# A change to a kernel

A Trainium2 kernel in raw Bass. Each change is traced through the code before it is run; then its result is given, and at the end why.

## The inputs

From the reference program:

~~~python
D_MODEL = 1024
BATCH = 1
SEQ = 512
DEPTH = 1
HEAD_DIM = 64
H_NSA = 4
H_DIL = 6
H_SB = 6
DIL_PAIRS = ((128, 1), (512, 4), (2048, 16))
N_DIL_GROUPS = len(DIL_PAIRS)
H_PER_DIL = H_DIL // N_DIL_GROUPS
CMP_LEN = 32
CMP_STRIDE = 16
CMP_HIDDEN = 128
SEL_BLOCK = 64
SEL_TOPK = 16
WIN_NSA = 512
Q_BLOCK = 128
D_FF = 4 * D_MODEL
N_SOFTMAX_HEADS = H_NSA + H_DIL
RMS_EPS = 1e-6
NEG_INF = -1e30
FORCE_BONUS = 1e4
NSA_Q_W = H_NSA * HEAD_DIM
NSA_KV_W = 6 * HEAD_DIM
NSA_GATE_W = 3 * H_NSA
DIL_W = 3 * H_DIL * HEAD_DIM
SB_W = 3 * H_SB * HEAD_DIM
D_PROJ = NSA_Q_W + NSA_KV_W + NSA_GATE_W + DIL_W + SB_W
PROJ_SPLITS = (NSA_Q_W, NSA_Q_W + NSA_KV_W, NSA_Q_W + NSA_KV_W + NSA_GATE_W,
               NSA_Q_W + NSA_KV_W + NSA_GATE_W + DIL_W)
D_CAT = (H_NSA + H_PER_DIL + H_SB) * HEAD_DIM
DEPTH_2 = 2
CHUNK = 64
N_MIXERS = 2
RWKV_HEAD = 64
RWKV_HEADS = D_MODEL // RWKV_HEAD
DECAY_LORA = 64
AAA_LORA = 64
MV_LORA = 32
GATE_LORA = 160
GN_EPS = 64e-5
CONV_WIDTH = 31
def setup_inputs(seed=0):
    out = dict(first_inputs(seed))
    for name, value in second_inputs(seed + 1).items():
        if name != "x":
            out[name + "_2"] = value
    return out
def setup_inputs(seed=0):
    import zlib
    import numpy as np
    out = dict(_drawn_inputs(seed))
    spreads = {}
    factors = {'norm_mix': 3.493,
     'qk_gain_nsa': 8.0,
     'qk_gain_dil': 8.0,
     'cmp_pe': 2.995,
     'mem_norm_g_2': 8.0,
     'norm_xattn_g_2': 8.0,
     'rwkv_w1_2': 3.434,
     'rwkv_w2_2': 3.43,
     'rwkv_ln_g_2': 3.316,
     'rwkv_ln_b_2': 8.0,
     'conv_b_in_2': 7.59,
     'conv_dw_b_2': 4.285,
     'conv_ln_g_2': 2.875,
     'conv_ln_b_2': 8.0,
     'conv_b_out_2': 5.16}
    for name, (base, spread) in spreads.items():
        noise = np.random.default_rng([zlib.crc32(name.encode()), seed]).standard_normal(out[name].shape)
        drawn = base * np.exp(spread * noise) if base else spread * noise
        out[name] = jnp.asarray(drawn.astype(out[name].dtype))
    for name, factor in factors.items():
        out[name] = (out[name] * factor).astype(out[name].dtype)
    return out
~~~

## The kernel

This version passes the check below. Parts that the changes do not touch are left out, as marked.

~~~python
from contextlib import ExitStack
import numpy as np
import concourse.bass as bass
from concourse import mybir
F32 = mybir.dt.float32
F32R = mybir.dt.float32r
ACT = mybir.ActivationFunctionType
ALU = mybir.AluOpType
AX = mybir.AxisListType
P = 128
T = 512
D = 1024
KD = D // P
HD = 64
NB = T // P
MEM = 256
RING = 4
# ... lines 18 to 22 left out
T_Q, T_CMP, T_KSEL, T_KWIN, T_V, T_DQ, T_DK, T_DV, T_SQ, T_SK, T_SV = 0, 2, 3, 4, 5, 6, 9, 12, 15, 18, 21
# ... lines 24 to 28 left out
FFN_PARTS = (12, 10)
# ... lines 30 to 36 left out
VEC = {}
# ... lines 38 to 42 left out
HEAD_TILES = 10
# ... lines 44 to 55 left out
class Signal:
    def __init__(self, nc, name):
        self.sem = nc.alloc_semaphore(name)
        self.base = 0
    def __call__(self, n):
        return self.base + n
class Mark:
    def __init__(self, signal):
        self.sem, self.base = signal.sem, signal.base
    def __call__(self, n):
        return self.base + n
class Arena:
    def __init__(self, k, start):
        self.k, self.at = k, start
    def tile(self, name, *shape, dtype=F32):
        self.k.tiles += 1
        t = self.k.nc.alloc_sbuf_tensor_at(f"{name}_{self.k.tiles}", [P, *shape], dtype, offset=self.at)
        self.at += 4 * int(np.prod(shape))
        return t
    def split(self, name, *shape):
        return Halves(self.tile(f"{name}_hi", *shape, dtype=F32R), self.tile(f"{name}_lo", *shape, dtype=F32R))
class Core:
    def __init__(self, nc):
        self.nc = nc
        self.signals, self.spare = {}, []
        self.tiles = 0
        self.chunk = 0
        self.first = self.limit = 0
    def tile(self, name, shape, dtype):
        self.tiles += 1
        return self.nc.sbuf_tensor(f"{name}_{self.tiles}", shape, dtype)
# ... lines 87 to 92 left out
    def marks(self, *names):
        self.sig(*names)
        out = [Mark(self.signals[n]) for n in names]
        return out if len(out) > 1 else out[0]
    def advance(self, count, *names):
        for n in names:
            self.signals[n].base += count
# ... lines 100 to 113 left out
class Split:
    def __init__(self, stack, k, name, *shape):
        self.hi = stack.enter_context(k.tile(f"{name}_hi", [P, *shape], F32R))
        self.lo = stack.enter_context(k.tile(f"{name}_lo", [P, *shape], F32R))
class Halves:
    def __init__(self, hi, lo):
        self.hi, self.lo = hi, lo
def as_float(t):
    return t.bitcast(F32)
class Start:
    EPS = [1e-6, 64e-6, 64e-5, 1e-5, 1.0]
    WARM = 1
    def __init__(self, k, a, hs, st):
# ... lines 127 to 133 left out
        self.gain, self.vecs, self.consts, self.made = k.marks("gain_landed", "vecs_landed", "consts_landed", "made")
        self.table, self.warmed = k.marks("copy_table", "array_warm")
        k.advance(1, "copy_table", "array_warm")
        self.marks = k.marks("squared", "squares_added", "ahead_hi", "ahead_lo")
        self.free, self.used, self.hi, self.lo = k.sig("bank_free", "chunk_used", "weights_hi", "weights_lo")
        self.hi, self.lo = k.marks("weights_hi", "weights_lo")
        self.slots = k.slots()
        self.handed = self.marks[3]
# ... lines 142 to 166 left out
        sq, ac, hi, lo = self.marks
# ... lines 168 to 178 left out
        sq, ac, hi, lo = self.marks
# ... lines 180 to 197 left out
    def vector(self, v):
        k = self.k
        sq, ac, hi, lo = self.marks
# ... lines 201 to 206 left out
        def split(n):
            v.wait_ge(self.hi.sem, self.hi(n + 1))
            v.tensor_tensor(k.w.lo[:, n, :], k.raw[:, n, :], as_float(k.w.hi[:, n, :]), ALU.subtract).then_inc(self.lo.sem, 1)
        split(0)
        v.wait_ge(self.gain.sem, self.gain(16))
# ... lines 212 to 229 left out
def open_ring(k, arena, n_chunks):
    rests = Arena(k, arena.at)
    k.raw, k.w = arena.tile("raw", RING, 1024), Halves(arena.tile("w_hi", RING, 1024, dtype=F32R), None)
    k.w.lo = rests.tile("w_lo", RING, 1024, dtype=F32R)
# ... lines 234 to 239 left out
    used = stage.marks[0]
# ... lines 241 to 244 left out
def passes(e, n, first, last):
# ... lines 246 to 249 left out
        yield a
    elif b > a:
        with e.Fori(a, b) as i:
            yield i
# ... lines 254 to 260 stand in the diff
        self.prev, self.fill, self.middle = prev, fill, middle
        self.released = k.marks("inputs_released") if release else None
        if release:
            k.advance(kt - 1, "inputs_released")
        self.m_tiles = m_tiles
        self.marks = k.marks("chunk_used", "bank_free", "weights_hi", "weights_lo", "fed")
        self.norm_marks = k.marks("summed", "root", "inverse", "squares_added")
        self.kt, self.per, self.packed = kt, -(-kt // 8), packed
        self.n_groups, N = m_tiles // 4, m_tiles * kt // 8 if packed else m_tiles * self.per
        assert not packed or (unroll and m_tiles * kt % 8 == 0)
        self.chunk, self.c0 = k.chunk, k.chunk - k.first
# ... lines 272 to 275 left out
        self.raw, self.w, self.slots = k.raw, k.w, k.slots()
        k.chunk += N
        k.advance(N, "chunk_used", "weights_hi", "weights_lo")
        k.advance(m_tiles, "bank_free")
# ... lines 280 to 286 left out
    def sync(self, sp):
        used, free, hi_r, lo_r, fed = self.marks
        lead = self.lead
        def load(i, j):
            if lead == RING:
                sp.wait_ge(used.sem, used(i * RING + (j + 1)))
            else:
                sp.wait_ge(lo_r.sem, lo_r(i * RING + (j + 1 + AHEAD)))
# ... lines 295 to 298 left out
            sp.dma_start(self.raw[:, s, :], source).then_inc(self.slots[s].sem, 16)
# ... lines 300 to 305 left out
    def tensor(self, pe):
        k, src, kt, per, width = self.k, self.src, self.kt, self.per, self.width
        used, free, hi_r, lo_r, fed = self.marks
# ... lines 309 to 319 left out
        if self.prev is not None:
            pe.wait_ge(free.sem, free(RING - self.prev))
# ... lines 322 to 332 left out
        for i in range(self.n_groups) if by_tile else passes(
# ... lines 334 to 336 left out
            if first_group and self.feed is not None:
                assert per == 1
                for q in range(kt):
                    pe.wait_ge(fed.sem, fed(q + 1))
                    for j in range(4):
                        if q == 0:
                            pe.wait_ge(lo_r.sem, lo_r(j + 1))
                            pe.wait_ge(free.sem, free(j + 1))
                        mm = sums(k.ps[:, self.bank + j, 0:width], j, q, 0, q == 0, q == kt - 1)
                        if q == kt - 1:
                            mm.then_inc(used.sem, 1)
                continue
# ... lines 349 to 354 stand in the diff
                    n = j * per + c
                    pe.wait_ge(lo_r.sem, lo_r(i * (4 * per) + (n + 1)))
                    for q in range(min(kt - 8 * c, 8)):
                        if first_group and j == 0 and self.ready is not None:
                            pe.wait_ge(self.ready.sem, self.ready(8 * c + q + 1))
                        mm = sums(k.ps[:, self.bank + j, 0:width], n, q, c, c == 0 and q == 0, 8 * c + q == kt - 1)
                        if self.released is not None and i == self.n_groups - 1 and j == 3 and q < kt - 1:
                            mm.then_inc(self.released.sem, 1)
                        if self.middle is not None:
                            self.middle(pe, 4 * i + j, q)
                    mm.then_inc(used.sem, 1)
                if self.fill is not None:
                    self.fill(pe, 4 * i + j)
                if self.norm and first_group and j == self.norm_at:
# ... lines 369 to 374 stand in the diff
        kt, src, width, early = self.kt, self.src, self.width, self.early
        used, lo_r = self.marks[0], self.marks[3]
        for q in range(first, last):
            at = m * kt + q
            if m < 2 and early:
                at = early * m + q if q < early else early + kt * m + q - early * m
            n, place = divmod(at, 8)
            if place == 0 or q == first:
                pe.wait_ge(lo_r.sem, lo_r(n + 1))
            if m == 0 and self.ready is not None:
                pe.wait_ge(self.ready.sem, self.ready(q + 1))
# ... lines 386 to 394 left out
    def split_hi(self, e, i, n):
        used, free, hi_r, lo_r, fed = self.marks
# ... lines 397 to 400 left out
        e.activation(self.w.hi[:, s, :], self.raw[:, s, :], ACT.Copy).then_inc(hi_r.sem, 1)
    def split_lo(self, e, i, n):
        used, free, hi_r, lo_r, fed = self.marks
# ... lines 404 to 406 left out
        e.tensor_tensor(self.w.lo[:, s, 512:1024], self.raw[:, s, 512:1024], as_float(self.w.hi[:, s, 512:1024]), ALU.subtract
                        ).then_inc(lo_r.sem, 1)
    def wait_summed(self, e, m):
        used, through = self.marks[0], self.through(m)
# ... lines 411 to 426 left out
    def scalar(self, e):
        k, per = self.k, self.per
        used, free, hi_r, lo_r, fed = self.marks
# ... lines 430 to 455 left out
    def gpsimd(self, e):
        k, per = self.k, self.per
        used, free, hi_r, lo_r, fed = self.marks
# ... lines 459 to 517 left out
    used, free = k.marks("chunk_used", "bank_free")
# ... lines 519 to 522 left out
class ClosingTile:
    SIDES = (slice(0, T // 2), slice(T // 2, T))
    BLOCKS = ((0, 1), (2, 3))
    def __init__(self, k, last):
        self.k, self.last = k, last
        self.closing = k.marks("side_product", "side_added", "side_squared", "side_summed", "side_root", "side_inverse", "side_spread")
        k.advance(1, "side_product")
        k.advance(2, "side_added", "side_squared", "side_summed", "side_root", "side_inverse", "side_spread")
        assert last.held == 1 and last.m_tiles == KD and last.bank == 0 and KD * last.kt % 8 == 0
    def side(self, pe, h, after):
        k, last, m = self.k, self.last, KD - 1
        kt, src = last.kt, last.src
        used, lo_r = last.marks[0], last.marks[3]
# ... lines 536 to 564 left out
    def tile(self, pe):
        k, last = self.k, self.last
        pe.wait_ge(last.evicted.sem, last.evicted(KD - 4 + RING))
        self.side(pe, 0, {})
        pe.wait_ge(last.added.sem, last.added(KD - 1))
        for b in range(4):
            pe.matmul(k.ps[:, 4 + b, 0:1], k.squares[:, b * P:(b + 1) * P], k.ones[:, 0:1], start=True, stop=False)
        pe.wait_ge(last.evicted.sem, last.evicted(KD - 1 + RING))
        self.side(pe, 1, {4: lambda pe: self.sums(pe, 0), 8: lambda pe: self.spreads(pe, 0)})
        self.sums(pe, 1)
        self.spreads(pe, 1)
# ... lines 576 to 603 left out
class Scratch:
    def __init__(self, squared, more=None):
        self.slots = [t[:, n, :] for t in (squared, more) if t is not None for n in range(2)]
        self.squared = squared
def residual(k, kt, src, tmp, per=1, bias=None, squares=True, gain=None, feed=None, early=None, bank=0, ready=None, prev=None,
             packed=False, fill=None, closing=False, interleaved=0, successor=None, joined=False):
    used, free, sq, ac = k.marks("chunk_used", "bank_free", "squared", "squares_added")
    hi_r, lo_r = k.marks("ahead_hi", "ahead_lo")
# ... lines 612 to 683 left out
    stage.handed = lo_r
    return stage
class Heads:
    TILES = [(T_Q, 0), (T_KSEL, 2), (T_KWIN, 3), (T_Q + 1, 0), (T_DQ, 4), (T_DK, 5), (T_DQ + 1, 4), (T_DK + 1, 5),
# ... lines 688 to 694 left out
        self.k, self.a, self.pj, self.pr, self.vt, self.kc, self.vc = k, a, pj, pj.pr, pj.vt, kc, vc
# ... lines 696 to 709 left out
        self.raw = start.sq[:, :, :].rearrange("p a t -> p (a t)")[:, 0:32 * N_CMP].rearrange("p (j n) -> p j n", n=N_CMP)
        small = Arena(k, start.sq_at)
        self.hid, self.hid_t, self.tmp = small.tile("chid", 2, 128), small.tile("chidt", 2, 32), small.tile("ck", 4, 32)
# ... lines 713 to 716 left out
        pr, vt = self.pr, self.vt
# ... lines 718 to 722 left out
    def done(self, ins, name, n=1):
# ... lines 724 to 738 left out
        elif n in (7, 8):
            self.pj.wait(v, "z_ready", 16)
        v.wait_ge(self.pj.free.sem, self.pj.free(t + 1 + RING))
        at = self.pr[:, self.TILES[n][0], :].rearrange("p (b t) -> p b t", b=NB)
# ... lines 743 to 746 left out
        kv = self.pr[:, T_CMP, :].rearrange("p (n j) -> p j n", j=16)
        for half in range(2):
# ... lines 749 to 821 left out
        k, tmp = self.k, self.tmp
# ... lines 823 to 825 left out
        tmp = self.tmp
# ... lines 827 to 850 left out
        tile, gain = self.TILES[t]
# ... lines 852 to 860 left out
    def turn(self, pe, i):
        b0 = 5 + i % 3
        if i == 0:
            self.pj.wait(pe, "weights_raw", 4 * self.pj.H)
            pe.wait_ge(self.pj.free.sem, self.pj.free(N_PROJ + RING))
        if i >= 3:
            self.wait(pe, "values_turned_out", i - 2)
        for b in range(NB):
            mm = pe.transpose(self.k.ps[:, b0, b * P:(b + 1) * P], self.pr[:, V_TILES[i], b * P:(b + 1) * P], self.k.ident)
        self.done(mm, "values_turned")
    def turned(self, v, i):
        self.wait(v, "values_turned", i + 1)
        self.done(v.tensor_copy(self.vt[:, :, i, :], self.k.ps[:, 5 + i % 3, :].rearrange("p (b d) -> p b d", b=NB)),
                  "values_turned_out")
class Projection:
# ... lines 876 to 880 left out
    TILES = [T_SV, T_SV + 1, T_SV + 2, T_SQ, T_SK, T_SQ + 1, T_SK + 1, T_SQ + 2, T_SK + 2] + \
        [t for t, _ in Heads.TILES] + [T_CMP, T_V, T_DV, T_DV + 1, T_DV + 2]
    def __init__(self, k, a, st, pr, vt, gates, cat):
        self.k, self.a, self.pr, self.vt, self.gates, self.cat = k, a, pr, vt, gates, cat
        self.sticks = [(h, kb) for h in range(self.H) for kb in (3, 2, 1, 0)]
        tile = lambda name, *shape: st.enter_context(k.tile(name, [P, *shape], F32))
        self.sp, self.at, self.valid = tile("sb_sp", 1280), tile("sb_at", 1280), tile("valid", 1)
        self.parts, self.negs = Split(st, k, "sb_parts", 1280), st.enter_context(k.tile("negs", [P, 2, P], F32R))
        self.used, self.free, self.inverse = k.marks("chunk_used", "bank_free", "inverse")
        self.raw_gates = pr[0:12, T_DV, :]
        self.s = {n: k.marks(n) for n in (
            "valid_loaded", "gate_sums", "gates_made", "gates_masked", "transposed", "transposed_out",
            "z_ready", "softplus_steps", "softplus_log", "softplus_raw", "softplus_ready", "softplus_hi", "softplus_lo",
            "log_weights", "weights_raw", "weights_ready", "negs_made", "sb_out", "sb_out_taken", "sb_out_hi")}
        n = len(self.sticks)
        for names, count in ((("valid_loaded",), 16), (("gate_sums", "gates_masked"), 1), (("gates_made",), 3),
                             (("transposed", "transposed_out"), 3), (("negs_made",), 2),
                             (("z_ready", "softplus_log", "softplus_raw", "softplus_ready", "softplus_hi", "softplus_lo", "log_weights",
                               "weights_raw", "weights_ready"), n), (("softplus_steps",), 2 * n), (("sb_out", "sb_out_taken", "sb_out_hi"), self.H)):
            k.advance(count, *names)
    def linear(self, hs, ready, between):
        return Linear(self.k, N_PROJ, KD, hs, act=self.in_scalar, vector=self.in_vector, pool=self.in_pool,
                      fill=self.in_tensor, unroll=True, norm=True, ready=ready, middle=self.amid, norm_at=1, between=between)
    def wait(self, e, name, n):
        e.wait_ge(self.s[name].sem, self.s[name](n))
    def done(self, ins, name, n=1):
# ... lines 907 to 909 left out
    def in_tensor(self, pe, t):
# ... lines 911 to 1041 left out
    def turn(self, pe, i):
        pe.wait_ge(self.free.sem, self.free(i + 1 + RING))
        for b in range(NB):
            mm = pe.transpose(self.k.ps[:, 5 + i, b * P:(b + 1) * P], self.pr[:, T_SV + i, b * P:(b + 1) * P], self.k.ident)
        self.done(mm, "transposed")
    def turned(self, act, i):
        self.wait(act, "transposed", i + 1)
        self.done(act.activation(self.vt[:, :, 4 + i, :], self.k.ps[:, 5 + i, :].rearrange("p (b d) -> p b d", b=NB), ACT.Copy),
                  "transposed_out")
# ... lines 1051 to 1092 left out
    def values(self, pe, h):
        o = 64 * (h % 2)
        self.wait(pe, "weights_ready", 4 * h + 4)
        for kb in range(4):
            mm = pe.matmul(self.k.ps[o:o + 64, 4, kb * P:T], self.vt[:, kb, 4 + h // 2, o:o + 64],
                           self.cut(self.at, 4 * h + 3 - kb, T - kb * P), start=(kb == 0), stop=(kb == 3),
                           skip_group_check=True)
        self.done(mm, "sb_out")
# ... lines 1101 to 1162 left out
class Softmax:
    NM, L, W, E, NMM, EL = range(6)
    def __init__(self, k, a, pj, heads, start):
        self.k, self.pj, self.heads = k, pj, heads
        self.pr, self.vt, self.cat, self.gates, self.kc, self.vc = pj.pr, pj.vt, pj.cat, pj.gates, heads.kc, heads.vc
        units = []
        for pair in range(2):
            for b, key in ((0, None), (1, T_KSEL), (2, T_KWIN)):
                for half in range(2):
                    units.append((T_Q + pair, half, key, (0, 64 * (b == 2)), 0, SLOPES[6 + 2 * pair + half]))
        for g in range(3):
            for j in range(2):
                units.append((T_DQ + g, j, T_DK + g, (1 + g, 64 * j), 1 + g, SLOPES[2 * g + j]))
        self.units, self.U = units, len(units)
        free = Arena(k, start.hs_at)
        heads.far = free.tile("dist", CST["fan"] - N_KEEP)
        self.dist = heads.far[:, 0:2048].rearrange("p (a t) -> p a t", a=4)
        self.dist_cmp = heads.far[:, 2048:2048 + 128].rearrange("p (a t) -> p a t", a=4)
        self.p_even, self.p_cmp, self.st = free.tile("sm_p", self.U - 4, T - P), free.tile("sm_pc", 2, 4, 32), free.tile("sm_st", 2, 6, 32)
        assert free.at <= start.hs_at + 2 * 4 * KD * T
        self.fourth = pj.sp[:, 0:T].rearrange("p (b t) -> p b t", b=NB)
        self.part = Linear(k, KD, 3, Halves(pj.cat.hi[:, 3:6, :], pj.cat.lo[:, 3:6, :]), packed=True, unroll=True)
# ... lines 1185 to 1204 left out
        bank, c = (0, 1, 2, 3, 0, 1)[u // 8 * 2 + u % 2], u % 8 // 2 * P
# ... lines 1206 to 1209 left out
        k, pr, vt, kc, vc, units = self.k, self.pr, self.vt, self.kc, self.vc, self.units
        U, part, probs, width, between, pt = self.U, self.part, self.probs, self.width, self.between, self.pt
        added, projected = self.part.marks[1], self.pj.free
        sc, bi, scaled, scaled_v, tr = k.sig("scores", "biased", "scaled_by_pool", "scaled_by_vector", "transposed")
# ... lines 1214 to 1239 left out
        def turn(qb, u):
            g = qb * U + u
            w_ = width(u, qb)
            if u % 3 == 2:
                pe.wait_ge(scaled_v.sem, scaled_v(qb * (U // 3) + u // 3 + 1))
            else:
                pe.wait_ge(scaled.sem, scaled(qb * (U - U // 3) + u - u // 3 + 1))
            if g >= 2:
                pe.wait_ge(pt_r.sem, pt_r(g - 1))
            for b in range(-(-w_ // P)):
                r = min(P, w_ - b * P)
                mm = pe.transpose(k.ps[0:r, 4 + g % 2, b * P:(b + 1) * P], probs(qb, u)[:, b * P:b * P + r], k.ident)
            mm.then_inc(tr.sem, 1)
        def values(qb, u):
            g, w_, out = qb * U + u, width(u, qb), 3 * qb + u // 6
            if u % 6 == 0 and out >= 2:
                pe.wait_ge(oe.sem, oe(out - 1))
            if u % 6 == 0 and out == 1:
                pe.wait_ge(added.sem, added(2 + RING))
            pe.wait_ge(pt_r.sem, pt_r(g + 2))
            nblk = -(-w_ // P)
            for b in range(nblk):
                r = min(P, w_ - b * P)
                for i in range(2):
                    _, half, key, (vtile, vcol), _, _ = units[u + i]
                    o = 64 * half
                    val = vc[0:r, :] if key is None else vt[:, b, vtile, vcol:vcol + 64]
                    mm = pe.matmul(k.ps[o:o + 64, 6 + out % 2, 0:P], val, pt(g + i)[0:r, b, :],
                                   start=(u % 6 == 0 and b == 0), stop=(u % 6 == 4 and b == nblk - 1))
                    if b == nblk - 1:
                        mm.then_inc(pv.sem, 1)
# ... lines 1271 to 1309 left out
        U, part, probs, stats, width, between = self.U, self.part, self.probs, self.stats, self.width, self.between
        added, NM = self.part.marks[1], self.NM
        sc, bi, ex, wt, scaled = k.sig("scores", "biased", "exps", "weights", "scaled_by_pool")
        scaled_v, tr, oh, oe, sm = k.sig("scaled_by_vector", "transposed", "mixer_out_hi", "mixer_out", "small_steps")
# ... lines 1314 to 1397 left out
        stats, width, pt, NM, L, E = self.stats, self.width, self.pt, self.NM, self.L, self.E
        NMM = self.NMM
        bi, ex, tr, pt_r, pv = k.sig("biased", "exps", "transposed", "transposed_out", "pv_done")
# ... lines 1401 to 1468 left out
        top = nc.sbuf_usable_end // 64 * 64 - 4 * 12 * T
# ... lines 1470 to 1477 left out
            vt = tile(mixers, "values", NB, 7, P)
# ... lines 1479 to 1494 left out
        tmp = Scratch(room.tile("sqr", 2, T), Arena(k, low + 144 * 1024).tile("sqr_more", 2, T))
# ... lines 1496 to 1508 left out
    half = F1 // P // 2
# ... lines 1510 to 1512 left out
        used, free, whole_r, hi, lo = k.marks("chunk_used", "bank_free", "hidden_whole", "hidden_hi", "hidden_lo")
        def act(e, i, j, free=free, hi=hi):
            e.wait_ge(free.sem, free(i * 4 + (j + 1 + RING)))
            e.activation(dyn(hid.hi, i * 4 + j), rl[:, j % 2, :], ACT.Square).then_inc(hi.sem, 1)
        def vector(e, i, j, used=used, free=free, whole_r=whole_r, hi=hi, lo=lo):
# ... lines 1518 to 1528 left out
        stages.append(Linear(k, half, KD, k.ahead, act=act, vector=vector, norm=(n == 0), bank=4, prev=KD,
                             ready=ready if n == 0 else None))
# ... lines 1531 to 1533 left out
        stages.append(residual(k, half, hid, tmp, per=2, squares=(n == 1), ready=made, prev=half, early=recurrence.load if n else None,
                               successor=recurrence if n else None))
    return stages
class Feed:
    def __init__(self, rec, i, whole, before=None):
        self.k, self.rec, self.i, self.whole, self.before = rec.k, rec, i, whole, before
        self.n = whole.shape[1]
        self.marks = rec.k.marks("mix_based", "mix_made", "fed_hi", "fed")
        self.handed = self.marks[3]
        rec.k.advance(KD, "mix_based", "mix_made", "fed_hi", "fed")
    def base(self, act, m):
        based, made, hi, fed = self.marks
# ... lines 1546 to 1551 left out
        based, made, hi, fed = self.marks
# ... lines 1553 to 1557 left out
        based, made, hi, fed = self.marks
# ... lines 1559 to 1563 left out
        based, made, hi, fed = self.marks
# ... lines 1565 to 1569 left out
    def __init__(self, rec, feed, last_square):
        k = rec.k
        self.k, self.rec, self.feed, self.last_square = k, rec, feed, last_square
        self.marks = k.marks("summed", "root", "inverse", "squares_added")
        self.squared, self.root_spread = k.marks("squared", "side_spread")
        k.advance(1, "summed", "root", "inverse", "side_spread")
# ... lines 1576 to 1660 left out
class Recurrence:
    C = 8
    L = 64
# ... lines 1664 to 1666 left out
        at = lambda kb: Arena(k, low + 1024 * kb)
# ... lines 1668 to 1791 left out
    def keys_tensor(self, pe, t):
# ... lines 1793 to 1868 left out
    def queries_tensor(self, pe, t):
# ... lines 1870 to 1967 left out
    def values_tensor(self, pe, t):
# ... lines 1969 to 2428 left out
class MemoryNorm:
    def __init__(self, k, a, low, done_with):
        self.k, self.a, self.used = k, a, done_with
        at = lambda kb: Arena(k, low + 1024 * kb)
        self.mem, self.sq = at(48).tile("mem", KD, MEM), at(40).tile("sqm", KD, MEM)
        self.root, self.bank = k.root[:, 0:MEM], k.ps[:, 5, 0:MEM]
        self.loaded, self.squared, self.added, self.summed, self.rooted, self.inverted = k.marks(
            "memory_loaded", "memory_squared", "memory_added", "memory_summed", "memory_root", "memory_inverse")
        k.advance(16, "memory_loaded")
        k.advance(KD, "memory_squared")
        k.advance(KD - 1, "memory_added")
        k.advance(1, "memory_summed", "memory_root", "memory_inverse")
# ... lines 2441 to 2461 left out
class GroupNorm:
    def __init__(self, k, a, recurrence, z, ms, room, late):
# ... lines 2464 to 2485 left out
    def sync(self, sp):
        k, a, ld = self.k, self.a, self.loaded
        hi_r, lo_r = self.splits
# ... lines 2489 to 2524 left out
    def fill(self, pe, t):
        k, sp_r, n1, rest = self.k, self.marks[6], self.marks[8], self.gains[3]
        if t == 1:
            pe.wait_ge(rest.sem, rest(1))
        if 1 <= t <= KD:
            if t >= 2:
                pe.wait_ge(n1.sem, n1(t - 1))
            c = (t - 1) * P
            pe.matmul(k.ps[:, 4, :], self.picks[:, c:c + P], self.rows[:, :], start=True, stop=True).then_inc(sp_r.sem, 1)
            self.gate(pe, t - 1)
    def scalar(self, act):
        k, y, ld = self.k, self.y, self.loaded
        me, ce, sq, va, rt, iv, sp_r, go, n1, n2, nd, zh, zl = self.marks
        normed, hi, fed = self.memory
        hi_r, lo_r = self.splits
# ... lines 2540 to 2567 left out
    def gpsimd(self, g):
        k = self.k
        hi_r, lo_r = self.splits
        for n in range(AHEAD):
            g.wait_ge(hi_r.sem, hi_r(n + 1))
            g.tensor_tensor(k.w.lo[:, n, :], k.raw[:, n, :], as_float(k.w.hi[:, n, :]), ALU.subtract).then_inc(lo_r.sem, 1)
# ... lines 2574 to 2577 left out
    def vector(self, v):
# ... lines 2579 to 2581 left out
        normed, hi, fed = self.memory
        def memory_rest(m):
            v.wait_ge(hi.sem, hi(m + 1))
            v.tensor_tensor(self.ms.lo[:, m, :], self.mem[:, m, :], as_float(self.ms.hi[:, m, :]), ALU.subtract
                            ).then_inc(fed.sem, 1)
# ... lines 2587 to 2614 left out
        for m in range(KD):
            v.wait_ge(sp_r.sem, sp_r(m + 1))
            v.scalar_tensor_tensor(y[:, m, :], y[:, m, :], k.vec("ln_g", m), k.ps[:, 4, :], ALU.mult, ALU.mult
                                   ).then_inc(n1.sem, 1)
            if m:
                rest(m - 1)
            shift(m)
# ... lines 2622 to 2655 stand in the diff
        self.k, self.km, self.vt = k, km, vt
        self.q, small = at(0).tile("q", KD, T), at(16)
        self.p, self.st, self.pt = small.tile("xp", 4, MEM), small.tile("xst", 3, 16), at(80).tile("xpt", 2, 2, T)
        self.out = Halves(at(0).tile("os_hi", KD, T, dtype=F32R), at(64).tile("os_lo", KD, T, dtype=F32R))
        self.marks = k.marks("scores", "maxima", "exps", "sums_inverted", "scaled", "transposed", "transposed_out",
                             "pv_done", "mixer_out_hi", "mixer_out")
        self.handed = self.marks[9]
        k.advance(self.U, "scores", "maxima", "exps", "sums_inverted", "scaled")
        k.advance(self.U // 2, "transposed", "transposed_out", "pv_done", "mixer_out_hi", "mixer_out")
    def queries(self, ready):
# ... lines 2666 to 2675 left out
        return Linear(k, KD, KD, k.ahead, vector=vector, act=act, fill=self.tensor_step, norm=True, bank=4, unroll=True,
                      ready=ready, prev=KD)
# ... lines 2678 to 2685 left out
    def tensor_step(self, pe, t):
        k = self.k
        sc, mx, ex, rc, wt, tr, te, po, oh, oe = self.marks
# ... lines 2689 to 2699 left out
        if n is not None:
            pe.wait_ge(wt.sem, wt(2 * n + 2))
            if n:
                pe.wait_ge(te.sem, te(n))
# ... lines 2704 to 2707 left out
            mm.then_inc(tr.sem, 1)
# ... lines 2709 to 2720 left out
    def vector_step(self, v, t):
        k, st = self.k, self.st
        sc, mx, ex, rc, wt, tr, te, po, oh, oe = self.marks
# ... lines 2724 to 2736 left out
    def scalar_step(self, act, t):
        k, st = self.k, self.st
        sc, mx, ex, rc, wt, tr, te, po, oh, oe = self.marks
# ... lines 2740 to 2746 left out
        if n is not None:
            h, qb = n // 2, 2 * (n % 2)
            act.wait_ge(tr.sem, tr(n + 1))
            if h >= 2:
                act.wait_ge(po.sem, po(2 * (h - 1)))
            act.activation(self.pt[:, h % 2, :, qb * P:(qb + 2) * P].rearrange("p m (u t) -> p u m t", u=2),
                           k.ps[:, 2, :].rearrange("p (u m t) -> p u m t", u=2, m=2), ACT.Copy).then_inc(te.sem, 1)
# ... lines 2754 to 2770 left out
class Conformer:
    PAIR_OPS = 2 * (TAPS - PE_TAPS)
    BOUNDS = (0, 0, 11, 31, 44, 64, 88, 108, 128)
    def __init__(self, k, at, top, ready, prev):
# ... lines 2775 to 2794 left out
        self.linear = Linear(k, 2 * KD, KD, k.ahead, act=self.inputs_scalar, vector=self.inputs_vector, pool=self.inputs_pool,
                             fill=self.inputs_tensor, unroll=True, norm=True, bank=4, ready=ready, prev=prev)
# ... lines 2797 to 2800 left out
        k.advance(KD, "conv_u_hi", "conv_u_lo")
        k.advance(1, "zeroed", "gn_mean", "gn_var", "gn_root", "gn_inverse")
        k.advance(KD * (TAPS - PE_TAPS), "taps_added")
        k.advance(KD, "gn_centred", "gn_squared", "gn_scaled", "gn_shifted", "fed_hi", "fed")
# ... lines 2805 to 2811 stand in the diff
    def taps(self):
        c = VEC["cdw"]
        return self.k.vecs[:, c:c + KD * TAPS].rearrange("p (m t) -> p m t", t=TAPS)[:, :, 0:PE_TAPS]
    def inputs_pool(self, g, i, j):
# ... lines 2816 to 2853 left out
    def taps_tensor(self, pe, m):
# ... lines 2855 to 2858 left out
        if m >= 4:
            pe.wait_ge(self.kept.sem, self.kept(m - 3))
# ... lines 2861 to 2866 left out
    def inputs_tensor(self, pe, t):
# ... lines 2868 to 2892 left out
    def diagonal(self, act, m):
# ... lines 2894 to 2897 left out
        for out, part in ((self.diag_hi[m % 2], as_float(self.taps_hi)), (self.diag_lo[m % 2], self.taps_lo)):
            for t in range(PE_TAPS):
                act.activation(out[:, t, :], self.k.ident, ACT.Copy, scale=part[:, m, t:t + 1]).then_inc(self.dg.sem, 1)
    def keep(self, act, pair):
        act.wait_ge(self.added.sem, self.added(self.PAIR_OPS * (pair + 1)))
        for m in (2 * pair, 2 * pair + 1):
            act.activation(self.y[:, m, :], self.k.ps[:, m % 4, :], ACT.Identity, bias=self.k.vec("cdw_b", m)
                           ).then_inc(self.kept.sem, 1)
    def mean_tensor(self, pe, m):
        pe.wait_ge(self.kept.sem, self.kept(max(m, 4) + 1))
        mm = pe.matmul(self.k.ps[:, 0, :], self.k.ones[:, :], self.y[:, m, :], start=(m == 0), stop=(m == KD - 1))
        if m == KD - 1:
            mm.then_inc(self.norm[0].sem, 1)
    def variance_tensor(self, pe, m):
# ... lines 2912 to 2914 left out
        if m == KD - 1:
            mm.then_inc(self.norm[3].sem, 1)
    def memory_tensor(self, pe, t):
        if t == 1:
            self.taps_tensor(pe, KD - 1)
        for m in {6: (0, 1, 2), 7: (3, 4, 5), 11: (6, 7)}.get(t, ()):
# ... lines 2921 to 2928 stand in the diff
        k, y = self.k, self.y
        me, ce, sq, va, rt, iv, n1, n2, hi, fed = self.norm
        self.taps_vector(v, self.BOUNDS[KD], 4 * self.PAIR_OPS)
        v.wait_ge(me.sem, me(1))
        for m in range(KD):
            v.scalar_tensor_tensor(y[:, m, :], k.ps[:, 0, :], -1.0 / D, y[:, m, :], ALU.mult, ALU.add).then_inc(ce.sem, 1)
# ... lines 2935 to 2937 left out
        def rest(m):
            v.wait_ge(hi.sem, hi(m + 1))
            v.tensor_tensor(self.out.lo[:, m, :], y[:, m, :], as_float(self.out.hi[:, m, :]), ALU.subtract
                            ).then_inc(fed.sem, 1)
# ... lines 2942 to 2948 left out
    def memory_scalar(self, act, i, j):
        k, y, m = self.k, self.y, 4 * i + j
        me, ce, sq, va, rt, iv, n1, n2, hi, fed = self.norm
# ... lines 2952 to 2958 left out
        if m == 14:
            act.wait_ge(va.sem, va(1))
            act.activation(self.rt[:, :], k.ps[:, 1, :], ACT.Sqrt, scale=1.0 / D, bias=k.bias[1e-5]).then_inc(rt.sem, 1)
# ... lines 2962 to 2967 left out
def conv_ffn(k, layer, at, tmp, ready, gain=None, closing=False):
# ... lines 2969 to 2976 left out
    for part, FT in enumerate(FFN_PARTS):
# ... lines 2978 to 3018 left out
        stages.append(Linear(k, 2 * FT, KD, k.ahead, act=act, vector=vector, pool=None if part else pool, unroll=True,
                             norm=(part == 0), bank=4,
                             ready=ready if part == 0 else None, prev=KD))
# ... lines 3022 to 3024 left out
        stages.append(residual(k, FT, a_, tmp, squares=(part == 1), gain=gain if part else None, ready=lo, prev=2 * FT,
                               packed=True, closing=closing and part == 1, interleaved=FT - 4))
        before += FT
    return stages
class FinalNorm(ClosingTile):
    def __init__(self, k, last, out):
        super().__init__(k, last)
        self.out = out
        self.stored = k.marks("final_normed", "stored")
# ... lines 3034 to 3065 left out
def second_block(k, a, recurrence, result):
    nc = k.nc
    low, top = k.low, nc.sbuf_usable_end // 64 * 64 - 4 * 2 * KD * T
# ... lines 3069 to 3071 left out
    k.raw, k.w = ring.tile("raw", RING, 1024), ring.split("w", RING, 1024)
    k.lead, k.first, k.limit = RING + AHEAD, k.chunk, k.n_chunks
    room = Arena(k, low + 151 * 1024)
    k.ahead = Arena(k, top).split("ahead", KD, T)
# ... lines 3076 to 3093 stand in the diff
        q = attention.queries(out.handed)
        os_ = residual(k, KD, attention.out, tmp, gain=f"ffn{layer}", ready=attention.handed, prev=KD)
        ffn = conv_ffn(k, layer, at, tmp, os_.handed, gain="mix1" if layer == 0 else None,
                       closing=(layer == 1))
        stages += [q, attention, os_, *ffn]
# ... lines 3099 to 3108 stand in the diff
def build(nc, a, out):
    k = Core(nc)
    k.wall = a["wall"]
    k.n_chunks = a["wall"].shape[0]
    k.x = nc.alloc_sbuf_tensor("x_stream", [P, KD, T], F32)
    k.squares_at = k.above()
    k.squares = nc.alloc_sbuf_tensor("squares", [P, T], F32)
    k.root_at = k.above()
    k.root = nc.alloc_sbuf_tensor("root", [P, T], F32)
# ... lines 3118 to 3134 left out
def chunks(w):
    K, M = w.shape
# ... lines 3137 to 3140 left out
def stream(w, early=0):
    K, M = w.shape
    tiles = w.reshape(K // P, P, M // P, P).transpose(2, 0, 1, 3)
    if early:
        first = np.concatenate([tiles[0, :early], tiles[1, :early], tiles[0, early:], tiles[1, early:]])
        tiles = np.concatenate([first, tiles[2:].reshape(-1, P, P)])
    tiles = tiles.reshape(-1, 8, P, P)
    return np.ascontiguousarray(tiles.transpose(0, 2, 1, 3)).reshape(-1, P, 1024)
# ... lines 3149 to 3154 stand in the diff
    q0, kv0, g0, d0, s0 = 0, 256, 640, 652, 1804
    kv = lambda n: c(kv0 + 64 * n, kv0 + 64 * n + 64)
    gate_cols, none = c(g0, d0).reshape(2, 2, 3).transpose(0, 2, 1).reshape(-1), np.full(P - 12, w_in.shape[1])
    w_in = np.concatenate([w_in, np.zeros((D, 1), w_in.dtype)], axis=1)
    cols = np.concatenate([c(0, 256), kv(0), kv(1), kv(2), kv(4), gate_cols, none, kv(3), kv(5), c(d0, s0), c(s0, s0 + 1152)])
    n = {m: np.asarray(v) for m, v in i.items()}
    fw = lambda l: interleave(n["ffn_w_in_2"][l], F2 // P)
    cut = FFN_PARTS[0] * P
    ffn = lambda l: [chunks(fw(l)[:, :2 * cut]), stream(n["ffn_w_out_2"][l][:cut], FFN_PARTS[0] - 4), chunks(fw(l)[:, 2 * cut:]),
                     stream(n["ffn_w_out_2"][l][cut:], FFN_PARTS[1] - 4)]
    wall = np.concatenate([chunks(w) if w.ndim == 2 else w for w in [
# ... lines 3166 to 3173 stand in the diff
    gains = np.concatenate([n["qk_gain_nsa"][0], n["qk_gain_dil"][0]])
    vecs = {"norm_mix": col(n["norm_mix"][0]), "norm_mlp": col(n["norm_mlp"][0]), "mem_norm": col(n["mem_norm_g_2"]),
            "mix0": col(n["norm_mix_g_2"][0]), "mix1": col(n["norm_mix_g_2"][1]),
            "xattn0": col(n["norm_xattn_g_2"][0]), "xattn1": col(n["norm_xattn_g_2"][1]),
# ... lines 3178 to 3203 left out
def constants():
# ... lines 3205 to 3222 left out
    m, half = np.arange(2 * HEAD_TILES)[None] // 2, np.arange(2 * HEAD_TILES)[None] % 2
# ... lines 3224 to 3246 left out
~~~

## The check

Each version is built for the chip and then run in the instruction-level simulator with its race detector on. The run must end, and the outputs must be finite and agree with the reference within bounds. A version can fail by a data race, a semaphore race, a deadlock, NaN or inf, wrong values, a read of memory that it has not written, or a refusal by the build. The simulator fills memory that was never written with NaN and refuses most reads of bytes that still belong to an earlier tile.

## Change 1, to the kernel above

~~~diff
--- before.py
+++ after.py
@@ -254,7 +254,8 @@
     yield from range(b, n)
 class Linear:
     def __init__(self, k, m_tiles, kt, src, act=None, vector=None, pool=None, width=T, feed=None, unroll=False,
-                 norm=False, bank=0, ready=None, prev=None, fill=None, release=False, middle=None, packed=False, held=0, early=0, norm_at=0, between=None):
+                 norm=False, bank=0, ready=None, prev=None, fill=None, release=False, middle=None, packed=False, held=0, early=0, norm_at=0, between=None, tokens=None):
+        self.tokens = tokens
         self.held, self.early, self.norm_at, self.between = held, early, norm_at, between
         self.k, self.kt, self.src, self.act, self.evict, self.pool = k, kt, src, act, vector, pool
         self.width, self.feed, self.norm, self.bank, self.ready, self.unroll = width, feed, norm, bank, ready, unroll
@@ -349,6 +350,11 @@
             for j in range(4):
                 if self.held and isinstance(i, int) and 4 * i + j == self.m_tiles - 1:
                     continue
+                if self.tokens is not None and 4 * i + j >= self.tokens:
+                    self.token_chunk(pe, 4 * i + j)
+                    if self.fill is not None:
+                        self.fill(pe, 4 * i + j)
+                    continue
                 if not (first_group and self.prev is not None):
                     pe.wait_ge(free.sem, free(i * 4 + (j + 1)))
                 for c in range(per):
@@ -369,6 +375,23 @@
                     pe.wait_ge(added.sem, added(0))
                     pe.matmul(k.ps[:, other, :], k.ones[:, :], k.squares[:, :], start=True, stop=True
                               ).then_inc(summed.sem, 1)
+    def token_chunk(self, pe, m):
+        k, src = self.k, self.src
+        used, free, lo_r = self.marks[0], self.marks[1], self.marks[3]
+        half, c = divmod(m - self.tokens, 4)
+        if c == 0:
+            pe.wait_ge(free.sem, free(self.tokens - 2 + 2 * half + RING))
+        pe.wait_ge(lo_r.sem, lo_r(m + 1))
+        s = (self.c0 + m) % RING
+        for q in range(2):
+            w, t = slice(q * 512, (q + 1) * 512), 2 * c + q
+            hi, lo = self.w.hi[:, s, w], self.w.lo[:, s, w]
+            for b in range(MEM // P):
+                out, at = k.ps[:, self.bank + 2 * half + b, :], slice(b * P, (b + 1) * P)
+                pe.matmul(out, src.hi[:, t, at], hi, start=(t == 0), stop=False)
+                pe.matmul(out, src.lo[:, t, at], hi, start=False, stop=False)
+                mm = pe.matmul(out, src.hi[:, t, at], lo, start=False, stop=(t == self.kt - 1))
+        mm.then_inc(used.sem, 1)
     def through(self, m):
         return self.kt + self.early if self.early and m == 0 else (m + 1) * self.kt
     def packed_tile(self, pe, m, out, first, last):
@@ -2622,34 +2645,23 @@
             gated(m)
         rest(KD - 1)
 class MemoryKeys:
-    def __init__(self, k, km, vt, turned):
-        self.k, self.km, self.vt, self.raw = k, km, vt, turned
-        self.used, self.free, self.tr, self.te = k.marks("chunk_used", "bank_free", "transposed", "transposed_out")
-        k.advance(4, "transposed", "transposed_out")
+    def __init__(self, k, km, vt):
+        self.k, self.km, self.vt = k, km, vt
+        self.used, self.free = k.marks("chunk_used", "bank_free")
     def taken(self, act, bank, m):
-        act.wait_ge(self.used.sem, self.used(m + 1))
-        out = self.km[:, m, :] if m < KD else self.raw[:, m - KD, :]
-        act.activation(out, self.k.ps[:, bank + m % 4, 0:MEM], ACT.Copy).then_inc(self.free.sem, 1)
-    def turn(self, pe, t):
-        if t == 0:
-            self.turns(pe)
-        self.kept(pe, t)
-    def turns(self, pe):
         k = self.k
-        pe.wait_ge(self.free.sem, self.free(2 * KD + RING))
-        for n in range(4):
-            mb, half = n % 2, n // 2
-            for q in range(4):
-                mm = pe.transpose(k.ps[:, 4 + n, q * P:(q + 1) * P], self.raw[:, 4 * half + q, mb * P:(mb + 1) * P], k.ident)
-            mm.then_inc(self.tr.sem, 1)
+        if m < KD:
+            act.wait_ge(self.used.sem, self.used(m + 1))
+            act.activation(self.km[:, m, :], k.ps[:, bank + m % 4, 0:MEM], ACT.Copy).then_inc(self.free.sem, 1)
+        elif m % 4 == 3:
+            half = m // 4 - 2
+            act.wait_ge(self.used.sem, self.used(m + 1))
+            for b in range(MEM // P):
+                act.activation(self.vt[:, b, half * 512:(half + 1) * 512], k.ps[:, bank + 2 * half + b, :], ACT.Copy
+                               ).then_inc(self.free.sem, 1 if half else 3)
     def kept(self, pe, t):
         if t == KD - 1:
-            pe.wait_ge(self.te.sem, self.te(4))
-    def turned(self, act):
-        for n in range(4):
-            act.wait_ge(self.tr.sem, self.tr(n + 1))
-            act.activation(self.vt[:, n % 2, (n // 2) * 512:(n // 2) * 512 + 512], self.k.ps[:, 4 + n, :], ACT.Copy
-                           ).then_inc(self.te.sem, 1)
+            pe.wait_ge(self.free.sem, self.free(2 * KD + RING))
 class Attention:
     U = 16
     def __init__(self, k, km, vt, at):
@@ -2805,7 +2817,7 @@
     def memory(self, keys, ms):
         self.keys = keys
         return Linear(self.k, 2 * KD, KD, ms, act=self.memory_scalar, vector=self.memory_vector, fill=self.memory_tensor,
-                      width=MEM, bank=4, unroll=True)
+                      width=MEM, bank=4, unroll=True, tokens=KD)
     def tap(self, m, t):
         c = VEC["cdw"] + TAPS * m + t
         return self.k.vecs[:, c:c + 1]
@@ -2921,8 +2933,6 @@
             self.mean_tensor(pe, m)
         for m in {13: (0, 1, 2, 3), 14: (4, 5, 6, 7)}.get(t, ()):
             self.variance_tensor(pe, m)
-        if t == 2 * KD - 1:
-            self.keys.turns(pe)
     def memory_vector(self, v, i, j):
         if i or j:
             return
@@ -3076,18 +3086,17 @@
     small = at(24)
     tmp = Scratch(small.tile("sqr", 2, T))
     ms, km, vt = at(32).split("ms", KD, MEM), at(48).tile("km", KD, MEM), at(56).tile("vt", 2, D)
-    turned = Arena(k, top + 24 * 1024).tile("kv_turned", KD, MEM)
     z = Halves(at(0).tile("z_hi", KD, T, dtype=F32R), at(80).tile("z_lo", KD, T, dtype=F32R))
     gn = GroupNorm(k, a, recurrence, z, ms, room, at(56))
     assert room.at <= top + 24 * 1024
-    keys = MemoryKeys(k, km, vt, turned)
+    keys = MemoryKeys(k, km, vt)
     def keys_scalar(act, i, j):
         m = 4 * i + j
         keys.taken(act, 0, m)
         if 2 <= m <= KD + 1:
             gn.rounded(act, m - 2)
-    kv = Linear(k, 2 * KD, KD, ms, act=keys_scalar, width=MEM, ready=gn.fed, fill=gn.fill, unroll=True)
-    out = residual(k, KD, z, tmp, gain="xattn0", ready=gn.handed, prev=0, fill=keys.turn, early=keys.turned)
+    kv = Linear(k, 2 * KD, KD, ms, act=keys_scalar, width=MEM, ready=gn.fed, fill=gn.fill, unroll=True, tokens=KD)
+    out = residual(k, KD, z, tmp, gain="xattn0", ready=gn.handed, fill=keys.kept)
     stages = [gn, kv, out]
     for layer in range(2):
         attention = Attention(k, km, vt, at)
@@ -3099,10 +3108,10 @@
         if layer:
             break
         conformer = Conformer(k, at, top, ffn[-1].handed, KD)
-        again = MemoryKeys(k, km, vt, turned)
+        again = MemoryKeys(k, km, vt)
         kv = conformer.memory(again, ms)
         out = residual(k, KD, conformer.out, tmp, bias="cb_out", gain="xattn1", ready=conformer.handed, prev=2 * KD,
-                       fill=again.kept, early=again.turned)
+                       fill=again.kept)
         stages += [conformer.linear, kv, out]
     run(k, *stages, FinalNorm(k, ffn[-1], result))
     close_ring(k)
@@ -3149,6 +3158,9 @@
 def interleave(w, pairs):
     K = w.shape[0]
     return w.reshape(K, 2, pairs, P).transpose(0, 2, 1, 3).reshape(K, -1)
+def by_tokens(w):
+    K, M = w.shape
+    return np.ascontiguousarray(w.reshape(K // P // 2, 2, P, M // 512, 512).transpose(3, 0, 2, 1, 4)).reshape(-1, P, 1024)
 def layout(i):
     c = lambda *s: np.arange(*s)
     w_in = np.asarray(i["w_in"])[0]
@@ -3166,8 +3178,8 @@
         w_in[:, cols.reshape(-1, P)[Projection.TILES].reshape(-1)], stream(n["w_out"][0][384:]), stream(n["w_out"][0][:384]),
         n["w_up"][0][:, :F1 // 2], n["w_down"][0][:F1 // 2], n["w_up"][0][:, F1 // 2:], n["w_down"][0][F1 // 2:],
         n["rwkv_w_k_2"][0], n["rwkv_w_r_2"][0], n["rwkv_w_v_2"][0],
-        n["xattn_w_kv_2"][0], n["rwkv_w_o_2"][0], n["xattn_w_q_2"][0], n["xattn_w_o_2"][0], *ffn(0),
-        interleave(n["conv_w_in_2"][0], 8), n["xattn_w_kv_2"][1], n["conv_w_out_2"][0],
+        n["xattn_w_kv_2"][0][:, :D], by_tokens(n["xattn_w_kv_2"][0][:, D:]), n["rwkv_w_o_2"][0], n["xattn_w_q_2"][0], n["xattn_w_o_2"][0], *ffn(0),
+        interleave(n["conv_w_in_2"][0], 8), n["xattn_w_kv_2"][1][:, :D], by_tokens(n["xattn_w_kv_2"][1][:, D:]), n["conv_w_out_2"][0],
         n["xattn_w_q_2"][1], n["xattn_w_o_2"][1], *ffn(1)]])
     col = lambda v: v.reshape(-1, P).T
     fdw = lambda l: n["ffn_dw_2"][l].reshape(3, 2, F2 // P, P).transpose(3, 2, 1, 0).reshape(P, -1)
~~~

### Trace

1. The hunks, in the diff's order.
   - `Linear.__init__` gains `tokens`.
   - `tensor` sends tiles `4*i+j >= tokens` to `token_chunk`, then to `fill`.
   - `token_chunk` swaps the operand roles. It touches banks `bank..bank+3`, ring slots, `bank_free`, `weights_lo` and `chunk_used`.
   - `MemoryKeys` loses `raw`, `turns`, `turned` and two semaphores. `taken` now writes `vt` directly and raises `bank_free` by 3 or 1. `kept` waits on `free`.
   - `conformer.memory` passes `tokens=KD`, and `memory_tensor` loses `keys.turns`.
   - `second_block` drops `kv_turned`. The first `out` loses `prev=0` and `early`; the second loses `early`.
   - `by_tokens` and the wall order change for the value halves.

2. Does the packed layout match the indices? `w.reshape(4, 2, 128, 2, 512).transpose(3, 0, 2, 1, 4)` has axes (half, c, partition, q, column), giving 8 chunks. Chunk `half*4+c` holds K-tile `2c+q` in columns `q*512..`. `divmod(m - 8, 4)` with `t = 2*c+q` reads exactly that: m=8 takes t=0,1, m=11 takes t=6,7, and m=12 starts half 1. The keys' 8 chunks plus these 8 equal the old 16, and the 3-D array passes through `w.ndim == 2 else w`.

3. Operands. Stationary `src.hi[:, t, at]` is [128 K, 128 tokens], and moving `hi` is [128 K, 512], both F32R. The output is [128 tokens, 512 fp32], one 2 KiB bank, the limit the Trainium skill gives for one matmul. The three products hi·hi, lo·hi and hi·lo are the usual split. `start` is true only for the first product at t=0, once per bank. The groups for b=0 and b=1 are in different banks, so neither clears the other's bits.

4. Values. Old `vt[:, mb, half*512+...]` held tokens of block mb as partitions and value columns along the row. The new copy of bank `2*half+b` into `vt[:, b, half*512:...]` is the same matrix without the transpose.

5. Bank reuse inside kv. Eviction of tile m brings `free` to base+5+m. At m=8 the wait is `free(8-2+4)` = 10, so six tiles are evicted (0..5); tiles 4 and 5 held banks +0 and +1. At m=12 the wait is `free(12)`, so tiles 6 and 7 have left banks +2 and +3. Both are exact, on ACT increments alone.

6. Count over the stage. Keys give 8, half 0 gives 3+3, half 1 gives 1+1: 16, equal to `advance(m_tiles, "bank_free")`. The levels are 12, 15, 18, 19, 20. Is an increment of 3 legal on an activation? The Trainium skill speaks of compute increments as 1. The helper `done(self, ins, name, n=1)` shows a count parameter, but its uses are left out. No printed line refuses it; this stays a small build risk.

7. Chunk accounting. `mm.then_inc(used.sem, 1)` fires once per chunk, after both q. `taken` at m=11 waits `used(12)` and at m=15 `used(16)`; in-order matmul completion covers both banks. Slot `(c0+m) % RING` is released by that same increment, so the split stages see the old rhythm. Does skipping m=8..10 on ACT deadlock? Of `free`, PE at m=12 needs only the key evictions, so no cycle appears there.

8. First `out`, prev removed, bank 0. Its base is kv base+16. Tile 0 waits base+17, reached at 18, with banks 0 and 1 copied. Tile 1 waits 18. Tile 2 waits 19, the copy of bank 2. Tile 3 waits 20, the copy of bank 3. The 3/1 weights are fitted to these waits.

9. Can another engine's increment meet the wait for 19? If the residual's eviction of tile 0 runs on Vector before ACT copies half 1, `free` reaches 19 without bank 2 being read. The removed `prev=0` wait used to forbid this. What could order it now is the weight split. ACT must issue the hi split of residual chunk AHEAD; if that sits behind the m=15 copy in its queue and `split_lo` waits that `hi_r` before Vector's eviction of tile 0, the eviction follows both copies. The names `split_hi`, `split_lo` and AHEAD fit such a lookahead, but the loop bodies are left out. The suspicion stays possible rather than shown.

10. Second `out`, bank 0, `prev=2*KD`. Its first wait is base'-12 = kv base+4, so all earlier tiles are free; kv's banks 4..7 are disjoint. The removed `turns(pe)` had also held PE until every eviction. Tile 4 waits base'+5, which needs all of kv plus one, or a mixture under the same question as step 9. Later `queries` uses bank 4 with `prev=KD`, waiting base'+4 = kv base+20, every kv copy.

11. `kept` at t=7 waits base+20, while tile 7 has already waited base'+8. PE's attention reads of `vt` lie behind that, given step 9's order.

12. Earlier writes of `vt`. It occupies 56..64 KiB, and GroupNorm also receives `at(56)`. Does ACT at m=11 overwrite live data there? PE fills of GroupNorm end at t=8, ahead of the chunk behind `used(12)`. `gn.rounded` of tile 7 sits at ACT m=9, before m=11; presumably it waits for Vector's last gating. What lives at 56 KiB and its last reader are left out. The conformer's arena is likewise unseen.

13. Full-width banks. The token tiles now fill columns 256..511 too. In the first kv, the visible GroupNorm matmul uses bank 4, outside 0..3. In the second, the mean uses bank 0 and the taps are kept from `m % 4`, outside 4..7. No printed line puts live data in the upper halves.

14. Weighing. Layout, operand roles, counts and bank waits agree exactly, and no certain fault appears. The riskiest new access is residual tile 2's write of bank 2 against ACT's half-1 copy. `free(j+1)` = base+19 closes it, provided Vector's tile-0 eviction follows the lookahead split. The remaining risks are a semaphore race there and a live buffer at 56 KiB. The forecast is a pass.

Verdict before the run: it passes the check (chance of passing: 75 in 100).

### Result

The version failed with a semaphore race.

~~~text
SemaphoreRace: PE (I-12217) waits for semaphore $118 bank_free >= 131, which can be met by Activation (I-17017) (incremented it to 131) and also by DVE (I-19427) (incremented it to 133): on hardware the wait may pass after either.
~~~

## Trying a fix

Step 9: 131 is the first `out`'s `free(3)` for tile 2, met by ACT's first half-1 copy; DVE's 133 is likely tile 0's eviction. PE must see every copy, as removed `turns` and `prev=0` ensured. Ending `token_chunk` with that wait covers both kv stages.

~~~diff
--- before.py
+++ after.py
@@ -393,4 +393,6 @@
                 mm = pe.matmul(out, src.hi[:, t, at], lo, start=False, stop=(t == self.kt - 1))
         mm.then_inc(used.sem, 1)
+        if m == self.m_tiles - 1:
+            pe.wait_ge(free.sem, free(self.m_tiles + RING))
     def through(self, m):
         return self.kt + self.early if self.early and m == 0 else (m + 1) * self.kt
~~~

PE stops at 132 until all four value copies are done, so every residual eviction follows the increments that the waits for 129 to 132 count. The second `out` gets the same order. ACT's last copies need only `used(16)`, already issued, so no cycle appears. No count or space changes. The remaining risk is a fault that the race hid: `vt` at 56 KiB is now written during kv, possibly over live GroupNorm or conformer data. A pass is likelier. Chance of passing: 77 in 100.

The patched version passed the check.

The run confirms that a wait at the end of `token_chunk` cures the race, and no fault showed at `vt`; the patched version was not run on a chip. It gives up the overlap of the first `out`'s first tiles with the half-1 copies. That the 133 is tile 0's eviction rests on left-out lines. The second `out` stopped no run, so no run tested its mend alone.

## Why change 1 failed

The rule behind the message: an increment that a wait does not count, but that can meet it in place of one that it counts, must be ordered after that wait, or after the increments that the wait counts. DVE's increment was ordered after neither. If DVE's release lands before the half-1 copy, this wait alone no longer keeps tile 2 off bank 2 while `vt` still needs it. The skill's PSUM page says the hardware does not arbitrate between engines on one bank.

The trace in hindsight. Step 9 asked the right question and described this very overtaking, and step 14 then closed it with "provided Vector's tile-0 eviction follows the lookahead split". That order was assumed. The printed lines do not show it. On PE, tile 0 waits on `bank_free` only for `free(1)`, met at base+18 by half 0. Its other waits are for its own chunk's `lo_r` and for `ready`, and no printed line puts either behind the half-1 copies. The removed `prev=0` had made PE wait `free(RING - self.prev)`, base+20, before any tile.

Step 8 read the 3/1 weights as "fitted to these waits". They match only while ACT alone increments. Step 11 relies on step 9's order too: `kept` at `KD - 1` comes after tile 2 has been written, so it cannot protect bank 2.

Step 6's doubt is answered: the build took the 3, which the patched version keeps. Step 10's mixture in the second `out` was not reached by the failing run. In the patched version the wait after the last token chunk puts all ACT copies before that stage's first tile.

To carry over. When a removed wait such as `prev=0` separated two stages that share a counting semaphore, check for each later wait whether the next stage's evictor, on another engine, can supply a count still owed by the previous stage's evictor. Weights that match the totals do not show which bank was released.
